# A change to a kernel

A Trainium2 kernel in raw Bass. Each change is traced through the code before it is run; then its result is given, and at the end why.

## The inputs

From the reference program:

~~~python
D_MODEL = 1024
BATCH = 1
SEQ = 256
DEPTH = 1
DEC_BATCH = 1
DEC_SEQ = 2048
PAST_LEN = 512
GRID_W = 64
H_RET = 4
HD_RET = 128
W_RET = H_RET * HD_RET
H_ML = 4
HD_ML = 128
W_ML = H_ML * HD_ML
MIX_W = W_RET + W_ML
N_DIR = 2
IN_COLS = 4 * W_RET + 4 * W_ML + 2 * N_DIR * H_ML
D_FF = 4 * D_MODEL
CHUNK = 128
CONV_W = 3
EPS = 1e-6
ROPE_BASE = 10000.0
F32 = jnp.float32
kernel_name = 'bidir_retention_mlstm_hybrid_dit_step'
_drawn_inputs = setup_inputs
def setup_inputs(seed: int = 0) -> dict:
    key = jax.random.key(seed)
    ks = jax.random.split(key, 26)
    def nrm(k, shape, s):
        return jax.random.normal(k, shape, F32) * s
    hidx = jnp.arange(H_RET, dtype=F32)
    gam = 1.0 - 2.0 ** (-5.0 - hidx)
    base_logit = jnp.log(gam) - jnp.log1p(-gam)
    f_bias = jnp.linspace(3.0, 6.0, H_ML, dtype=F32)
    i_b = nrm(ks[16], (DEPTH, N_DIR, 1, H_ML), 0.1)
    f_b = f_bias + nrm(ks[17], (DEPTH, N_DIR, 1, H_ML), 0.1)
    return {
        'x_prompt': nrm(ks[0], (BATCH, SEQ, D_MODEL), 1.0),
        'x_sample': nrm(ks[1], (DEC_BATCH, DEC_SEQ, D_MODEL), 1.0),
        'state_ret': nrm(ks[2], (DEC_BATCH, DEPTH, N_DIR, H_RET, HD_RET, HD_RET), 0.5),
        'state_mlstm_C': nrm(ks[3], (DEC_BATCH, DEPTH, N_DIR, H_ML, HD_ML, HD_ML), 0.5),
        'state_mlstm_n': nrm(ks[4], (DEC_BATCH, DEPTH, N_DIR, H_ML, HD_ML), 0.5),
        'state_mlstm_m': nrm(ks[5], (DEC_BATCH, DEPTH, N_DIR, H_ML), 0.5),
        'c': nrm(ks[6], (DEC_BATCH, D_MODEL), 1.0),
        'c_ctx': nrm(ks[7], (D_MODEL,), 1.0),
        'w_ada': nrm(ks[8], (DEPTH, D_MODEL, 6 * D_MODEL), 0.5 * D_MODEL ** -0.5),
        'b_ada': nrm(ks[9], (DEPTH, 6 * D_MODEL), 0.1),
        'norm1_g': 1.0 + nrm(ks[10], (DEPTH, D_MODEL), 0.05),
        'norm2_g': 1.0 + nrm(ks[11], (DEPTH, D_MODEL), 0.05),
        'w_in': nrm(ks[12], (DEPTH, D_MODEL, IN_COLS), D_MODEL ** -0.5),
        'conv_w': nrm(ks[13], (DEPTH, CONV_W, 2 * W_ML), CONV_W ** -0.5),
        'ret_decay_logit': base_logit + nrm(ks[14], (DEPTH, N_DIR, H_RET), 0.1),
        'mlstm_gate_bias': jnp.concatenate([i_b, f_b], axis=2),
        'ret_gn_g': 1.0 + nrm(ks[18], (DEPTH, W_RET), 0.05),
        'mlstm_gn_g': 1.0 + nrm(ks[19], (DEPTH, W_ML), 0.05),
        'w_out': nrm(ks[20], (DEPTH, MIX_W, D_MODEL), MIX_W ** -0.5),
        'w_ff1': nrm(ks[21], (DEPTH, D_MODEL, D_FF), D_MODEL ** -0.5),
        'w_ff2': nrm(ks[22], (DEPTH, D_FF, D_MODEL), D_FF ** -0.5),
        'final_g': 1.0 + nrm(ks[23], (D_MODEL,), 0.05),
    }
def setup_inputs(seed=0):
    import zlib
    import numpy as np
    out = dict(_drawn_inputs(seed))
    spreads = {}
    factors = {'state_ret': 4.597,
     'state_mlstm_C': 4.732,
     'state_mlstm_n': 8.0,
     'state_mlstm_m': 8.0,
     'ret_gn_g': 8.0,
     'mlstm_gn_g': 8.0,
     'norm2_g': 4.447}
    for name, (base, spread) in spreads.items():
        noise = np.random.default_rng([zlib.crc32(name.encode()), seed]).standard_normal(out[name].shape)
        drawn = base * np.exp(spread * noise) if base else spread * noise
        out[name] = __import__('jax').numpy.asarray(drawn.astype(out[name].dtype))
    for name, factor in factors.items():
        out[name] = (out[name] * factor).astype(out[name].dtype)
    return out
~~~

## The kernel

This version passes the check below. Parts that the changes do not touch are left out, as marked.

~~~python
from contextlib import ExitStack
import concourse.bass as bass
from concourse import mybir
# ... lines 4 to 9 stand in the diff
KT = D // P
HEADS = 4
HD = 128
W = HEADS * HD
AUG = HD + 1
CTX = 256
LAT = 2048
CTX_TILES = CTX // P
TILES = (CTX + LAT) // P
PAIRS = TILES // 2
TOKENS = CTX + LAT
FF = 4 * D
FF_CHUNKS = FF // P
BLK = 512
MOD = 6 * D
EPS = 1e-6
# ... lines 26 to 28 left out
ROWS = 8
FAR = 1e30
def over_tiles(engine, body):
    for j in range(2):
        body(0, j, 0)
    with engine.Fori(1, PAIRS) as pair:
        for j in range(2):
            body(pair, j, 1)
def build(nc, a, out):
    with ExitStack() as ctx:
        def dram(name, shape):
            return nc.dram_tensor(name, shape, F32).ap()
        s = {
            "mod": dram("mod_rows", [2, MOD]),
            "qkv": dram("qkv_rows", [TOKENS, 4 * W]),
            "mqk": dram("mqk_rows", [TOKENS + 4, 2 * W]),
            "mqk2": dram("conv_rows", [TOKENS, 2 * W]),
            "gate": dram("gate_rows_out", [TOKENS, D]),
            "rows": dram("scalar_rows", [5 * ROWS, TOKENS]),
            "mdec": dram("backward_decays", [TILES, HEADS]),
# ... lines 49 to 55 stand in the diff
            def sb(name, shape):
                return c2.enter_context(nc.sbuf_tensor(name, shape, F32))
            keep = {
                "ident": ident,
                "grows": sb("grows", [P, TOKENS]),
                "mret": sb("mret", [P, HEADS, P]),
                "qdec": sb("qdec", [P, 2, HEADS, P]),
# ... lines 63 to 67 left out
            gate_rows(nc, a, s, keep, out)
            backward_scan(nc, a, s, keep, out)
            forward_scan(nc, a, s, keep, out)
        keep = {"ident": ident}
        output(nc, a, s, keep)
        mlp(nc, a, s, keep, out)
class Scope:
# ... lines 75 to 82 stand in the diff
        self.sems.append(self.nc.alloc_semaphore(name=f"{self.name}_{name}"))
        return self.sems[-1]
# ... lines 85 to 90 stand in the diff
    with ExitStack() as ctx:
        m = Scope(nc, ctx, "mod")
        cond = m.sb("cond", [P, 2, KT])
        sig = m.sb("sig", [P, 2, KT])
        act_c = m.sb("act", [P, 2, KT])
        w = m.sb("w", [P, RING, KT, BLK])
        bias = m.sb("bias", [2, RING, BLK])
        row = m.sb("row", [2, 2, BLK])
        acc = m.ps("acc", [P, 2, BLK])
        cond_loaded, sig_done, silu_done = m.sem("cond_loaded"), m.sem("sig_done"), m.sem("silu_done")
        w_loaded = [m.sem(f"w_loaded{j}") for j in range(RING)]
        product, row_ready = m.sem("product"), m.sem("row_ready")
        row_stored = [m.sem(f"row_stored{j}") for j in range(2)]
        ident_loaded = m.sem("ident_loaded")
        w_ada = a["w_ada"][0].rearrange("(p k) n -> p k n", k=KT)
        block = ctx.enter_context(nc.Block())
# ... lines 107 to 113 left out
        def _(sp):
            sp.dma_start(cond[:, 0, :], a["c_ctx"].rearrange("(p k) -> p k", k=KT)).then_inc(cond_loaded, 16)
            sp.dma_start(cond[:, 1, :], a["c"][0].rearrange("(p k) -> p k", k=KT)).then_inc(cond_loaded, 16)
            sp.dma_start(keep["ident"][:, :], a["ident"]).then_inc(ident_loaded, 16)
            def load(r, j):
                n = r * RING + j
                if not (isinstance(r, int) and r == 0):
                    sp.wait_ge(row_ready, n - RING + 1)
                sp.dma_start(w[:, j, :, :], w_ada[:, :, bass.ts(n, BLK)]).then_inc(w_loaded[j], 16)
                sp.dma_start(bias[:, j, :], a["b_ada"][0:1, bass.ts(n, BLK)].to_broadcast([2, BLK])
                             ).then_inc(w_loaded[j], 16)
            over_blocks(sp, load)
            sp.wait_ge(ident_loaded, 16)
        @block.scalar
        def _(act):
            act.wait_ge(cond_loaded, 32)
            act.activation(sig[:, :, :], cond[:, :, :], ACT.Sigmoid).then_inc(sig_done, 1)
        @block.tensor
        def _(pe):
            pe.wait_ge(silu_done, 1)
            def multiply(r, j):
                n = r * RING + j
                pe.wait_ge(w_loaded[j], 32 * (r + 1))
                if not (isinstance(r, int) and n < 2):
                    pe.wait_ge(row_ready, n - 1)
                for k in range(KT):
                    last = pe.matmul(acc[0:2, j % 2, :], act_c[:, :, k], w[:, j, k, :], start=(k == 0), stop=(k == KT - 1))
                last.then_inc(product, 1)
            over_blocks(pe, multiply)
        @block.vector
        def _(dve):
            dve.wait_ge(sig_done, 1)
            dve.tensor_tensor(act_c[:, :, :], cond[:, :, :], sig[:, :, :], ALU.mult).then_inc(silu_done, 1)
            def add_bias(r, j):
                n = r * RING + j
                dve.wait_ge(product, n + 1)
                if not (isinstance(r, int) and n < 2):
                    dve.wait_ge(row_stored[j % 2], 16 * (2 * r + j // 2))
                dve.tensor_tensor(row[:, j % 2, :], acc[0:2, j % 2, :], bias[:, j, :], ALU.add).then_inc(row_ready, 1)
            over_blocks(dve, add_bias)
        @block.gpsimd
        def _(pool):
            def store(r, j):
                n = r * RING + j
                pool.wait_ge(row_ready, n + 1)
                pool.dma_start(s["mod"][:, bass.ts(n, BLK)], row[:, j % 2, :]).then_inc(row_stored[j % 2], 16)
            over_blocks(pool, store)
            for j in range(2):
                pool.wait_ge(row_stored[j], 16 * NB // 2)
# ... lines 163 to 167 left out
def projection(nc, a, s, keep):
    NB = 8
    ident = keep["ident"]
    with ExitStack() as ctx:
# ... lines 172 to 177 left out
        hT = m.sb("hT", [P, 2, KT, P])
# ... lines 179 to 183 left out
        scale = m.sb("scale", [P, D])
        rope = m.sb("rope", [P, 2, 2, HD // 2])
        turn = m.sb("turn", [P, 2, HEADS, HD // 2])
        junk = m.sb("junk", [P, D])
        ssq = m.sb("ssq", [P, 2])
        mean = m.sb("mean", [P, 2])
        rstd = m.sb("rstd", [P, 2])
        power = m.sb("power", [P, 1])
        zrow = m.sb("zrow", [4, 2 * W])
        acc = m.ps("acc", [P, 4, BLK])
        tps = m.ps("tps", [P, KT, P])
        gps = m.ps("gps", [P, BLK])
        w_loaded = [m.sem(f"w_loaded{n}") for n in range(NB)]
        wg_loaded, gb_loaded = m.sem("wg_loaded"), m.sem("gb_loaded")
        gb_zero, wg_zero, wg_ready = m.sem("gb_zero"), m.sem("wg_zero"), m.sem("wg_ready")
        mod_loaded, gnorm_loaded = m.sem("mod_loaded"), m.sem("gnorm_loaded")
        scale_ready = m.sem("scale_ready")
        x_loaded = [m.sem(f"x_loaded{j}") for j in range(2)]
        ssq_ready, mean_ready, rstd_ready = m.sem("ssq_ready"), m.sem("mean_ready"), m.sem("rstd_ready")
        scaled, h_ready = m.sem("scaled"), m.sem("h_ready")
        transposed, hT_ready = m.sem("transposed"), m.sem("hT_ready")
        product, gate_product = m.sem("product"), m.sem("gate_product")
# ... lines 206 to 212 left out
        power_ready = m.sem("power_ready")
        block = ctx.enter_context(nc.Block())
# ... lines 215 to 218 left out
            def load(pair, j, seq):
                t = 2 * pair + j
                if seq == 1:
                    sp.wait_ge(transposed, t - 1)
                src = a["x_sample"][0, bass.ts(t - CTX_TILES, P), :] if seq else a["x_prompt"][0, bass.ts(t, P), :]
                sp.dma_start(x[:, j, :], src).then_inc(x_loaded[j], 16)
                if seq:
                    sp.wait_ge(staged[1], t - 1)
                    sp.dma_start(rope[:, j, :, :], a["rope"][bass.ts(t - CTX_TILES, P), :, :]).then_inc(x_loaded[j], 16)
# ... lines 228 to 423 left out
def gate_rows(nc, a, s, keep, out):
    G = 64
# ... lines 426 to 435 left out
        final = m.sb("final", [G, 4, TILES, P])
# ... lines 437 to 449 left out
        block = ctx.enter_context(nc.Block())
# ... lines 451 to 459 left out
        def _(sp):
            sp.dma_start(logit[:, :], a["ret_decay_logit"].rearrange("o d h -> o (d h)").to_broadcast([P, 8])
                         ).then_inc(loaded, 16)
            sp.dma_start(shapes[:, :, :], a["shapes"]).then_inc(loaded, 16)
            sp.dma_start(cols[:, :], a["cols"]).then_inc(loaded, 16)
            sp.wait_ge(m_zero, 1)
            for d in range(2):
                sp.dma_start(m_in[32 * d:32 * d + 4, CTX_TILES:CTX_TILES + 1],
                             a["state_mlstm_m"][0, 0, d, :].rearrange("(h o) -> h o", o=1)).then_inc(m_loaded, 16)
# ... lines 469 to 562 left out
        def _(pool):
            pool.memset(m_in[:, :], 0.0).then_inc(m_zero, 1)
            pool.wait_ge(dve_step, DV_FINAL + 3 + 5)
            for kind, src in ((U, ping), (EN, pong), (WE, cum_b), (MX, logi), (WI, logf)):
                for d in range(2):
                    at = kind * ROWS + 4 * d
                    pool.dma_start(s["rows"][at:at + 4, :], src[32 * d:32 * d + 4, :, :].rearrange("p c t -> p (c t)")
                                   ).then_inc(stored, 16)
            for d in range(2):
                pool.dma_start(out["m"][0, 0, d, :].rearrange("(h o) -> h o", o=1), m_ctx[32 * d:32 * d + 4, :]
                               ).then_inc(stored, 16)
            pool.dma_start(s["mdec"].rearrange("c (h o) -> h c o", o=1), logf[32:36, :, 0:1], allow_slow_non_contiguous=True
                           ).then_inc(stored, 16)
            pool.wait_ge(stored, 13 * 16)
# ... lines 577 to 594 left out
        at = slice(W + h * AUG, W + (h + 1) * AUG)
        last = dve.scalar_tensor_tensor(out=new[:, at], in0=old[:, at], scalar=mdec(h),
                                        in1=kv_ml(h), op0=ALU.mult, op1=ALU.add)
# ... lines 598 to 626 left out
        block = ctx.enter_context(nc.Block())
# ... lines 628 to 660 left out
        def _(act):
            def silu(pair, j, seq):
                r = 2 * pair + j
                act.wait_ge(conv_sum, r + 1)
                if seq:
                    act.wait_ge(q_ready, r - 1)
                act.activation(sig[:, j, :], xs[:, j, 1, :], ACT.Sigmoid).then_inc(sig_ready, 1)
            over_tiles(act, silu)
# ... lines 669 to 754 left out
def forward_scan(nc, a, s, keep, out):
    ident = keep["ident"]
    with ExitStack() as ctx:
# ... lines 758 to 780 left out
        mean = m.sb("mean", [P, 8])
        var = m.sb("var", [P, 8])
        rstd = m.sb("rstd", [P, 8])
        power = m.sb("power", [P, 8])
# ... lines 785 to 802 left out
        squared, normed, y_ready = m.sem("squared"), m.sem("normed"), m.sem("y_ready")
        y_stored = [m.sem(f"y_stored{j}") for j in range(2)]
        zeroed, cached, ctx_stored = m.sem("zeroed"), m.sem("cached"), m.sem("ctx_stored")
        power_ready = m.sem("power_ready")
        block = ctx.enter_context(nc.Block())
# ... lines 808 to 867 left out
        def _(pe):
            def chunk_step(pair, j, seq):
# ... lines 870 to 896 left out
                for d in range(2):
                    for h in range(HEADS):
                        at = slice(W + h * AUG, W + (h + 1) * AUG)
                        pe.matmul(num(d, h), aml[:, d, h, :], v1[:, j, h, :], start=True, stop=False)
                        last = pe.matmul(num(d, h), mlq(d, h), (state if d == 0 else bst)[:, j, at],
# ... lines 902 to 905 left out
                for h in range(HEADS):
                    at = slice(h * HD, (h + 1) * HD)
                    pe.matmul(sc[:, 0, at], kret[:, at], qkv[:, j, 2, at], start=True, stop=True)
                for h in range(HEADS):
                    last = pe.matmul(kvm(h), kml[:, h * HD:(h + 1) * HD], v1[:, j, h, :], start=True, stop=True)
# ... lines 911 to 913 left out
        def _(dve):
# ... lines 915 to 917 left out
            def chunk_step(pair, j, seq):
# ... lines 919 to 924 left out
                for d in range(2):
                    for h in range(HEADS):
                        last = dve.scalar_tensor_tensor(out=wts[:, d, h, :], in0=wide[:, j, 0, 4 * d + h, :],
# ... lines 928 to 941 left out
                for d in range(2):
                    last = dve.tensor_tensor(aml[:, d, :, :], sc[:, 1, :].rearrange("p (h t) -> p h t", h=HEADS),
# ... lines 944 to 957 left out
                for d, dst in ((0, o[:, HEADS:2 * HEADS, :]), (1, hb[:, :, :])):
                    last = dve.tensor_tensor(dst.rearrange("p (b g) e -> p b g e", g=2), head_sum(d),
                                             den2[:, 4 * d:4 * d + 4].rearrange("p (b g o) -> p b g o", g=2, o=1)
                                             .to_broadcast([P, 2, 2, HD]), ALU.mult)
                last.then_inc(h_part, 1)
                dve.wait_ge(h_part, c + 1)
                dve.tensor_tensor(o[:, HEADS:2 * HEADS, :], o[:, HEADS:2 * HEADS, :], hb[:, :, :], ALU.add).then_inc(o_ready, 1)
# ... lines 965 to 972 left out
                dve.tensor_reduce(mean[:, :], o[:, :, :], AX_X, ALU.add).then_inc(norm_step, 1)
                dve.wait_ge(norm_step, 5 * c + 1)
                dve.tensor_scalar(mean[:, :], mean[:, :], 1.0 / HD, None, ALU.mult).then_inc(norm_step, 1)
                dve.wait_ge(norm_step, 5 * c + 2)
                wide_mean = mean[:, :].rearrange("p (h o) -> p h o", o=1).to_broadcast([P, 2 * HEADS, HD])
                dve.tensor_tensor(o[:, :, :], o[:, :, :], wide_mean, ALU.subtract).then_inc(centred, 1)
                dve.wait_ge(squared, c + 1)
                dve.wait_ge(centred, c + 1)
                dve.tensor_reduce(var[:, :], y[:, j, :].rearrange("p (h e) -> p h e", e=HD), AX_X, ALU.add).then_inc(norm_step, 1)
                dve.wait_ge(norm_step, 5 * c + 3)
                dve.tensor_scalar(var[:, :], var[:, :], 1.0 / HD, EPS, ALU.mult, ALU.add).then_inc(norm_step, 1)
                dve.wait_ge(norm_step, 5 * c + 5)
                wide_std = rstd[:, :].rearrange("p (h o) -> p h o", o=1).to_broadcast([P, 2 * HEADS, HD])
                dve.tensor_tensor(y[:, j, :].rearrange("p (h e) -> p h e", e=HD), o[:, :, :], wide_std, ALU.mult).then_inc(normed, 1)
                dve.wait_ge(normed, c + 1)
                dve.tensor_tensor(y[:, j, :], y[:, j, :], gate[:, j, :], ALU.mult).then_inc(y_ready, 1)
            over_tiles(dve, chunk_step)
        @block.gpsimd
        def _(pool):
            for j in range(2):
                last = pool.memset(v1[:, j, :, HD:AUG], 1.0)
            last.then_inc(ones_ready, 1)
            pool.memset(power[:, :], -0.5).then_inc(power_ready, 1)
            pool.wait_ge(power_ready, 1)
            def chunk_step(pair, j, seq):
# ... lines 998 to 1000 left out
                pool.tensor_tensor(kret[:, :].rearrange("p (h e) -> p h e", h=HEADS),
                                   qkv[:, j, 1, :].rearrange("p (h e) -> p h e", h=HEADS),
                                   keep["kdec"][:, 0:4].rearrange("p (h o) -> p h o", o=1).to_broadcast([P, HEADS, HD]),
                                   ALU.mult).then_inc(kret_ready, 1)
                pool.wait_ge(cols_ready, c + 1)
                pool.tensor_tensor(kml[:, :].rearrange("p (h e) -> p h e", h=HEADS),
                                   qk[:, j, W:2 * W].rearrange("p (h e) -> p h e", h=HEADS),
                                   cols[:, WE, 0:4].rearrange("p (h o) -> p h o", o=1).to_broadcast([P, HEADS, HD]),
                                   ALU.mult).then_inc(kml_ready, 1)
                pool.wait_ge(norm_step, 5 * c + 4)
                pool.tensor_tensor(rstd[:, :], var[:, :], power[:, :], ALU.pow).then_inc(norm_step, 1)
                pool.wait_ge(y_ready, c + 1)
                pool.dma_start(s["y"][bass.ts(c, P), :], y[:, j, :]).then_inc(y_stored[j], 16)
            over_tiles(pool, chunk_step)
            for j in range(2):
                pool.wait_ge(y_stored[j], 16 * PAIRS)
def output(nc, a, s, keep):
# ... lines 1018 to 1030 stand in the diff
        gain = m.sb("gain", [P, D])
        junk = m.sb("junk", [P, D])
        ssq = m.sb("ssq", [P, 2])
        rstd = m.sb("rstd", [P, 2])
        mean = m.sb("mean", [P, 2])
        power = m.sb("power", [P, 1])
# ... lines 1037 to 1045 stand in the diff
        x1_stored = [m.sem(f"x1_stored{j}") for j in range(2)]
        hT_stored = [m.sem(f"hT_stored{j}") for j in range(2)]
        power_ready = m.sem("power_ready")
        block = ctx.enter_context(nc.Block())
        @block.sync
        def _(sp):
            def load(pair, j, seq):
                t = 2 * pair + j
                if seq:
                    sp.wait_ge(x1_ready, t - 1)
                sp.dma_start(y[:, j, :], s["y"][bass.ts(t, P), :]).then_inc(loaded[j], 16)
                src = a["x_sample"][0, bass.ts(t - CTX_TILES, P), :] if seq else a["x_prompt"][0, bass.ts(t, P), :]
                sp.dma_start(x[:, j, :], src).then_inc(loaded[j], 16)
            for j in range(2):
# ... lines 1060 to 1066 stand in the diff
                                 ).then_inc(mod_loaded, 16)
            sp.dma_start(gain[:, :], a["norm2_g"].to_broadcast([P, D])).then_inc(mod_loaded, 16)
            with sp.Fori(1, PAIRS) as pair:
                for j in range(2):
                    load(pair, j, 1)
        @block.scalar
        def _(act):
            def tile_step(pair, j, seq):
# ... lines 1075 to 1117 stand in the diff
                                         op0=ALU.add, op1=ALU.mult).then_inc(scale_ready, 1)
# ... lines 1119 to 1125 stand in the diff
                dve.tensor_tensor(x1[:, j, :], acc[:, j, :, :].rearrange("p n c -> p (n c)"), g1[:, seq, :], ALU.mult
                                  ).then_inc(gated, 1)
                dve.wait_ge(gated, t + 1)
                dve.wait_ge(loaded[j], 32 * (pair + 1))
                dve.tensor_tensor(x1[:, j, :], x1[:, j, :], x[:, j, :], ALU.add).then_inc(x1_ready, 1)
                dve.wait_ge(ssq_ready, t + 1)
                dve.tensor_scalar(mean[:, j:j + 1], ssq[:, j:j + 1], 1.0 / D, EPS, ALU.mult, ALU.add).then_inc(rstd_step, 1)
                dve.wait_ge(rstd_step, 2 * t + 2)
                if seq:
                    dve.wait_ge(h_T, t - 1)
                dve.scalar_tensor_tensor(out=h[:, j, :], in0=x1[:, j, :], scalar=rstd[:, j:j + 1], in1=scale[:, seq, :],
# ... lines 1137 to 1142 stand in the diff
            pool.memset(power[:, :], -0.5).then_inc(power_ready, 1)
            pool.wait_ge(power_ready, 1)
            def store(pair, j, seq):
                t = 2 * pair + j
                pool.wait_ge(x1_ready, t + 1)
# ... lines 1148 to 1325 stand in the diff
        "b_ada", "norm1_g", "norm2_g", "w_in", "conv_w", "ret_decay_logit", "mlstm_gate_bias", "ret_gn_g", "mlstm_gn_g",
        "w_out", "w_ff1", "w_ff2", "final_g"]
_OUTS = [("y_p", (1, 256, 1024)), ("y_s", (1, 2048, 1024)), ("ret", (1, 1, 2, 4, 128, 128)), ("C", (1, 1, 2, 4, 128, 128)),
         ("n", (1, 1, 2, 4, 128)), ("m", (1, 1, 2, 4))]
def shape_constants():
    import numpy as np
    i = np.arange(128, dtype=np.float32)
# ... lines 1333 to 1337 left out
    rows = np.arange(2048, dtype=np.float32) // 64
    grid_cols = np.arange(2048, dtype=np.float32) % 64
# ... lines 1340 to 1359 left out
~~~

## The check

Each version is built for the chip and then run in the instruction-level simulator with its race detector on. The run must end, and the outputs must be finite and agree with the reference within bounds. A version can fail by a data race, a semaphore race, a deadlock, NaN or inf, wrong values, a read of memory that it has not written, or a refusal by the build. The simulator fills memory that was never written with NaN and refuses most reads of bytes that still belong to an earlier tile.

## Change 1, to the kernel above

~~~diff
--- before.py
+++ after.py
@@ -4,6 +4,7 @@
 ALU = mybir.AluOpType
 ACT = mybir.ActivationFunctionType
 F32 = mybir.dt.float32
+F32R = mybir.dt.float32r
 AX_X = mybir.AxisListType.X
 P = 128
 D = 1024
@@ -49,7 +50,7 @@
             "bst": dram("backward_states", [TILES, P, STATE]),
             "y": dram("mixed_rows", [TOKENS, D]),
             "x1": dram("residual_rows", [TOKENS, D]),
-            "h2T": dram("mlp_in", [P, KT, TOKENS]),
+            "h2T": dram("mlp_in", [P, 2, KT, TOKENS]),
         }
         ident = ctx.enter_context(nc.sbuf_tensor("ident", [P, P], F32))
         with ExitStack() as c2:
@@ -75,8 +76,8 @@
     def __init__(self, nc, ctx, name):
         self.nc, self.ctx, self.name, self.sems = nc, ctx, name, []
         ctx.callback(self.close)
-    def sb(self, name, shape):
-        return self.ctx.enter_context(self.nc.sbuf_tensor(f"{self.name}_{name}", shape, F32))
+    def sb(self, name, shape, dtype=F32):
+        return self.ctx.enter_context(self.nc.sbuf_tensor(f"{self.name}_{name}", shape, dtype))
     def ps(self, name, shape):
         return self.ctx.enter_context(self.nc.psum_tensor(f"{self.name}_{name}", shape, F32))
     def sem(self, name):
@@ -85,6 +86,12 @@
     def close(self):
         self.nc.clear_and_free_semaphores(self.sems)
         self.nc.all_engine_barrier()
+def product(pe, acc, n, left, right):
+    for k in range(n):
+        pe.matmul(acc, left(1, k), right(0, k), start=(k == 0), stop=False)
+        pe.matmul(acc, left(0, k), right(1, k), start=False, stop=False)
+        last = pe.matmul(acc, left(0, k), right(0, k), start=False, stop=(k == n - 1))
+    return last
 def modulation(nc, a, s, keep):
     NB = MOD // BLK
     RING = 4
@@ -1018,13 +1025,14 @@
     ident = keep["ident"]
     with ExitStack() as ctx:
         m = Scope(nc, ctx, "out")
-        w = m.sb("w", [P, KT, D])
+        w = m.sb("w", [P, 2, KT, D], F32R)
+        raw = m.sb("raw", [P, KT, BLK])
         y = m.sb("y", [P, 2, D])
         x = m.sb("x", [P, 2, D])
-        yT = m.sb("yT", [P, 2, KT, P])
+        yT = m.sb("yT", [P, 2, 2, KT, P], F32R)
         x1 = m.sb("x1", [P, 2, D])
         h = m.sb("h", [P, 2, D])
-        hT = m.sb("hT", [P, 2, KT, P])
+        hT = m.sb("hT", [P, 2, 2, KT, P], F32R)
         g1 = m.sb("g1", [P, 2, D])
         shift = m.sb("shift", [P, 2, D])
         scale = m.sb("scale", [P, 2, D])
@@ -1037,9 +1045,10 @@
         yT_ps = m.ps("yT_ps", [P, KT, P])
         hT_ps = m.ps("hT_ps", [P, KT, P])
         acc = m.ps("acc", [P, 2, 2, BLK])
+        w_hi, w_lo, yT_lo, hT_lo = m.sem("w_hi"), m.sem("w_lo"), m.sem("yT_lo"), m.sem("hT_lo")
         w_loaded, mod_loaded, scale_ready = m.sem("w_loaded"), m.sem("mod_loaded"), m.sem("scale_ready")
         loaded = [m.sem(f"loaded{j}") for j in range(2)]
-        y_T, yT_ready, product = m.sem("y_T"), m.sem("yT_ready"), m.sem("product")
+        y_T, yT_ready, product_done = m.sem("y_T"), m.sem("yT_ready"), m.sem("product_done")
         gated, x1_ready, ssq_ready = m.sem("gated"), m.sem("x1_ready"), m.sem("ssq_ready")
         rstd_step, scaled, h_ready = m.sem("rstd_step"), m.sem("scaled"), m.sem("h_ready")
         h_T, hT_ready = m.sem("h_T"), m.sem("hT_ready")
@@ -1060,7 +1069,8 @@
                 load(0, j, 0)
             w_out = a["w_out"][0].rearrange("(k p) n -> p k n", p=P)
             for n in range(2):
-                sp.dma_start(w[:, :, n * BLK:(n + 1) * BLK], w_out[:, :, n * BLK:(n + 1) * BLK]).then_inc(w_loaded, 16)
+                sp.wait_ge(w_lo, n)
+                sp.dma_start(raw[:, :, :], w_out[:, :, n * BLK:(n + 1) * BLK]).then_inc(w_loaded, 16)
             for seq in range(2):
                 for dst, at in ((g1, 2), (shift, 3), (scale, 4)):
                     sp.dma_start(dst[:, seq, :], s["mod"][seq:seq + 1, at * D:(at + 1) * D].to_broadcast([P, D])
@@ -1075,43 +1085,49 @@
                 t = 2 * pair + j
                 act.wait_ge(y_T, t + 1)
                 if seq:
-                    act.wait_ge(product, t - 1)
-                act.activation(yT[:, j, :, :], yT_ps[:, :, :], ACT.Copy).then_inc(yT_ready, 1)
+                    act.wait_ge(product_done, t - 1)
+                act.activation(yT[:, j, 0, :, :], yT_ps[:, :, :], ACT.Copy).then_inc(yT_ready, 1)
                 act.wait_ge(x1_ready, t + 1)
                 act.wait_ge(ssq_ready, t)
                 if seq:
                     act.wait_ge(rstd_step, 2 * (t - 1))
                 act.activation(junk[:, :], x1[:, j, :], ACT.Square, accum_out=ssq[:, j:j + 1]).then_inc(ssq_ready, 1)
                 act.wait_ge(h_T, t + 1)
-                act.wait_ge(hT_stored[j], 16 * pair)
-                act.activation(hT[:, j, :, :], hT_ps[:, :, :], ACT.Copy).then_inc(hT_ready, 1)
+                act.wait_ge(hT_stored[j], 32 * pair)
+                act.activation(hT[:, j, 0, :, :], hT_ps[:, :, :], ACT.Copy).then_inc(hT_ready, 1)
+            for n in range(2):
+                act.wait_ge(w_loaded, 16 * (n + 1))
+                act.activation(w[:, 0, :, n * BLK:(n + 1) * BLK], raw[:, :, :], ACT.Copy).then_inc(w_hi, 1)
             over_tiles(act, tile_step)
         @block.tensor
         def _(pe):
-            pe.wait_ge(w_loaded, 32)
+            pe.wait_ge(w_lo, 2)
             def tile_step(pair, j, seq):
                 t = 2 * pair + j
                 pe.wait_ge(loaded[j], 32 * (pair + 1))
-                pe.wait_ge(yT_ready, t)
+                pe.wait_ge(yT_lo, t)
                 for k in range(KT):
                     last = pe.transpose(yT_ps[:, k, :], y[:, j, k * P:(k + 1) * P], ident[:, :])
                 last.then_inc(y_T, 1)
-                pe.wait_ge(yT_ready, t + 1)
+                pe.wait_ge(yT_lo, t + 1)
                 if seq:
                     pe.wait_ge(gated, t - 1)
                 for n in range(2):
-                    for k in range(KT):
-                        last = pe.matmul(acc[:, j, n, :], yT[:, j, k, :], w[:, k, n * BLK:(n + 1) * BLK],
-                                         start=(k == 0), stop=(k == KT - 1))
-                last.then_inc(product, 1)
+                    last = product(pe, acc[:, j, n, :], KT, lambda part, k: yT[:, j, part, k, :],
+                                   lambda part, k: w[:, part, k, n * BLK:(n + 1) * BLK])
+                last.then_inc(product_done, 1)
                 pe.wait_ge(h_ready, t + 1)
-                pe.wait_ge(hT_ready, t)
+                pe.wait_ge(hT_lo, t)
                 for k in range(KT):
                     last = pe.transpose(hT_ps[:, k, :], h[:, j, k * P:(k + 1) * P], ident[:, :])
                 last.then_inc(h_T, 1)
             over_tiles(pe, tile_step)
         @block.vector
         def _(dve):
+            for n in range(2):
+                dve.wait_ge(w_hi, n + 1)
+                at = slice(n * BLK, (n + 1) * BLK)
+                dve.tensor_tensor(w[:, 1, :, at], raw[:, :, :], w[:, 0, :, at].bitcast(F32), ALU.subtract).then_inc(w_lo, 1)
             dve.wait_ge(mod_loaded, 7 * 16)
             for seq in range(2):
                 dve.scalar_tensor_tensor(out=scale[:, seq, :], in0=scale[:, seq, :], scalar=1.0, in1=gain[:, :],
@@ -1119,7 +1135,10 @@
             dve.wait_ge(scale_ready, 2)
             def tile_step(pair, j, seq):
                 t = 2 * pair + j
-                dve.wait_ge(product, t + 1)
+                dve.wait_ge(yT_ready, t + 1)
+                dve.tensor_tensor(yT[:, j, 1, :, :], yT_ps[:, :, :], yT[:, j, 0, :, :].bitcast(F32), ALU.subtract
+                                  ).then_inc(yT_lo, 1)
+                dve.wait_ge(product_done, t + 1)
                 dve.wait_ge(x1_stored[j], 16 * pair)
                 if seq:
                     dve.wait_ge(h_ready, t - 1)
@@ -1137,6 +1156,9 @@
                                          op0=ALU.mult, op1=ALU.mult).then_inc(scaled, 1)
                 dve.wait_ge(scaled, t + 1)
                 dve.tensor_tensor(h[:, j, :], h[:, j, :], shift[:, seq, :], ALU.add).then_inc(h_ready, 1)
+                dve.wait_ge(hT_ready, t + 1)
+                dve.tensor_tensor(hT[:, j, 1, :, :], hT_ps[:, :, :], hT[:, j, 0, :, :].bitcast(F32), ALU.subtract
+                                  ).then_inc(hT_lo, 1)
             over_tiles(dve, tile_step)
         @block.gpsimd
         def _(pool):
@@ -1148,178 +1170,230 @@
                 pool.dma_start(s["x1"][bass.ts(t, P), :], x1[:, j, :]).then_inc(x1_stored[j], 16)
                 pool.wait_ge(rstd_step, 2 * t + 1)
                 pool.tensor_tensor(rstd[:, j:j + 1], mean[:, j:j + 1], power[:, 0:1], ALU.pow).then_inc(rstd_step, 1)
-                pool.wait_ge(hT_ready, t + 1)
-                pool.dma_start(s["h2T"][:, :, bass.ts(t, P)], hT[:, j, :, :]).then_inc(hT_stored[j], 16)
+                pool.wait_ge(hT_lo, t + 1)
+                for part in range(2):
+                    pool.dma_start(s["h2T"][:, part, :, bass.ts(t, P)], hT[:, j, part, :, :].bitcast(F32)).then_inc(hT_stored[j], 16)
             over_tiles(pool, store)
             for j in range(2):
                 pool.wait_ge(x1_stored[j], 16 * PAIRS)
-                pool.wait_ge(hT_stored[j], 16 * PAIRS)
+                pool.wait_ge(hT_stored[j], 32 * PAIRS)
 def mlp(nc, a, s, keep, out):
-    BLOCKS = [(at, min(BLK, TOKENS - at)) for at in range(0, TOKENS, BLK)]
-    NBL = len(BLOCKS)
+    HALF = TILES // 2
+    HT = HALF * P
+    BLOCKS = 3
+    SIZE = HT // BLOCKS
+    PB = SIZE // P
+    CHUNK_PAIRS = FF_CHUNKS // 2
     with ExitStack() as ctx:
         m = Scope(nc, ctx, "mlp")
-        hT = m.sb("hT", [P, KT, TOKENS])
-        total = m.sb("total", [P, TILES, D])
-        w1 = m.sb("w1", [P, 2, KT, P])
-        w2 = m.sb("w2", [P, 2, D])
-        fT = m.sb("fT", [P, 2, TOKENS])
-        up = m.ps("up", [P, 2, BLK])
+        hT = m.sb("hT", [P, 2, KT, HT], F32R)
+        total = m.sb("total", [P, HALF, D])
+        raw1 = m.sb("raw1", [P, 2, KT, P])
+        raw2 = m.sb("raw2", [P, 2, D])
+        w1 = m.sb("w1", [P, 2, 2, KT, P], F32R)
+        w2 = m.sb("w2", [P, 2, 2, D], F32R)
+        rel = m.sb("rel", [P, 2, SIZE])
+        sq = m.sb("sq", [P, 2, SIZE])
+        fT = m.sb("fT", [P, 2, 2, HT], F32R)
+        x1 = m.sb("x1", [P, 2, D])
+        g2 = m.sb("g2", [P, D])
+        gain = m.sb("gain", [P, D])
+        ssq = m.sb("ssq", [P, 2])
+        mean = m.sb("mean", [P, 2])
+        rstd = m.sb("rstd", [P, 2])
+        power = m.sb("power", [P, 1])
+        up = m.ps("up", [P, BLOCKS, BLK])
         down = m.ps("down", [P, 4, BLK])
-        hT_loaded = [m.sem(f"hT_loaded{i}") for i in range(NBL)]
+        hT_loaded = [m.sem(f"hT_loaded{i}") for i in range(BLOCKS)]
         w_loaded = [m.sem(f"w_loaded{j}") for j in range(2)]
-        total_zero = m.sem("total_zero")
-        up_done, relu_done, squared = m.sem("up_done"), m.sem("relu_done"), m.sem("squared")
+        w_hi, w_lo = m.sem("w_hi"), m.sem("w_lo")
+        up_done, relu_done, sq_ready, f_hi, f_lo = (m.sem(n) for n in ("up_done", "relu_done", "sq_ready", "f_hi", "f_lo"))
         down_done, added = m.sem("down_done"), m.sem("added")
+        g2_loaded, gain_loaded, power_ready = m.sem("g2_loaded"), m.sem("gain_loaded"), m.sem("power_ready")
+        gated, x2_ready, ssq_ready = m.sem("gated"), m.sem("x2_ready"), m.sem("ssq_ready")
+        mean_ready, rstd_ready, y_ready = m.sem("mean_ready"), m.sem("rstd_ready"), m.sem("y_ready")
+        x1_loaded = [m.sem(f"x1_loaded{j}") for j in range(2)]
+        y_stored = [m.sem(f"y_stored{j}") for j in range(2)]
         w_ff1 = a["w_ff1"][0].rearrange("(k p) f -> p k f", p=P)
         w_ff2 = a["w_ff2"][0]
-        matmuls = ctx.enter_context(ExitStack())
-        block = matmuls.enter_context(nc.Block())
-        def bank(j, i):
-            return (NBL * j + i) % 2
-        def over_chunks(engine, body):
+        block = ctx.enter_context(nc.Block())
+        def down_bank(j, t, n):
+            return (2 * HALF * j + 2 * t + n) % 4
+        def over_chunks(engine, half, body):
+            lead = half * CHUNK_PAIRS
             for j in range(2):
-                body(0, j)
-            with engine.Fori(1, FF_CHUNKS // 2) as pair:
+                body(lead, j, half)
+            with engine.Fori(lead + 1, lead + CHUNK_PAIRS) as pair:
                 for j in range(2):
-                    body(pair, j)
+                    body(pair, j, half)
         @block.sync
         def _(sp):
-            def load(pair, j):
+            def load_w(pair, j, half):
                 f = 2 * pair + j
-                if not isinstance(pair, int):
-                    sp.wait_ge(down_done, 2 * TILES * (f - 1))
-                sp.dma_start(w1[:, j, :, :], w_ff1[:, :, bass.ts(f, P)]).then_inc(w_loaded[j], 16)
-                sp.dma_start(w2[:, j, :], w_ff2[bass.ts(f, P), :]).then_inc(w_loaded[j], 16)
-            load(0, 0)
-            for i, (at, size) in enumerate(BLOCKS):
-                sp.dma_start(hT[:, :, at:at + size], s["h2T"][:, :, at:at + size]).then_inc(hT_loaded[i], 16)
-            load(0, 1)
-            with sp.Fori(1, FF_CHUNKS // 2) as pair:
-                for j in range(2):
-                    load(pair, j)
+                at = f - half * FF_CHUNKS
+                if not (isinstance(pair, int) and pair == 0):
+                    sp.wait_ge(w_lo, 2 * (f - 1))
+                sp.dma_start(raw1[:, j, :, :], w_ff1[:, :, bass.ts(at, P)]).then_inc(w_loaded[j], 16)
+                sp.dma_start(raw2[:, j, :], w_ff2[bass.ts(at, P), :]).then_inc(w_loaded[j], 16)
+            def load_x1(t):
+                if t >= 2:
+                    sp.wait_ge(y_stored[t % 2], 16 * (t // 2))
+                sp.dma_start(x1[:, t % 2, :], s["x1"][t * P:(t + 1) * P, :]).then_inc(x1_loaded[t % 2], 16)
+            sp.dma_start(gain[:, :], a["final_g"].rearrange("(o n) -> o n", o=1).to_broadcast([P, D])).then_inc(gain_loaded, 16)
+            for half in range(2):
+                lead = half * CHUNK_PAIRS
+                if half:
+                    sp.wait_ge(up_done, BLOCKS * FF_CHUNKS)
+                for i in range(BLOCKS):
+                    for part in range(2):
+                        sp.dma_start(hT[:, part, :, i * SIZE:(i + 1) * SIZE].bitcast(F32),
+                                     s["h2T"][:, part, :, half * HT + i * SIZE:half * HT + (i + 1) * SIZE]
+                                     ).then_inc(hT_loaded[i], 16)
+                    if i == 0:
+                        load_w(lead, 0, half)
+                load_w(lead, 1, half)
+                for i in range(2):
+                    load_x1(half * HALF + i)
+                with sp.Fori(lead + 1, lead + CHUNK_PAIRS) as pair:
+                    for j in range(2):
+                        load_w(pair, j, half)
+                for t in range(half * HALF, (half + 1) * HALF):
+                    if t == CTX_TILES:
+                        sp.wait_ge(gated, CTX_TILES)
+                    if t in (0, CTX_TILES):
+                        seq = int(t == CTX_TILES)
+                        sp.dma_start(g2[:, :], s["mod"][seq:seq + 1, 5 * D:6 * D].to_broadcast([P, D])).then_inc(g2_loaded, 16)
+                    if t + 2 < (half + 1) * HALF:
+                        load_x1(t + 2)
         @block.scalar
         def _(act):
-            def activate(pair, j):
+            def activate(pair, j, half):
                 f = 2 * pair + j
-                for i, (at, size) in enumerate(BLOCKS):
-                    q = NBL * f + i
+                for i in range(BLOCKS):
+                    q = BLOCKS * f + i
+                    b = (BLOCKS * j + i) % 2
+                    ahead = not (isinstance(pair, int) and q < 2)
                     act.wait_ge(up_done, q + 1)
-                    if not isinstance(pair, int) and i == 0:
-                        act.wait_ge(down_done, 2 * TILES * (f - 1))
-                    act.activation(fT[:, j, at:at + size], up[:, bank(j, i), 0:size], ACT.Relu
-                                   ).then_inc(relu_done, 1)
+                    if ahead:
+                        act.wait_ge(f_hi, q - 1)
+                    act.activation(rel[:, b, :], up[:, i, 0:SIZE], ACT.Relu).then_inc(relu_done, 1)
+                    if ahead:
+                        act.wait_ge(f_lo, q - 1)
                     act.wait_ge(relu_done, q + 1)
-                    act.activation(fT[:, j, at:at + size], fT[:, j, at:at + size], ACT.Square).then_inc(squared, 1)
-            over_chunks(act, activate)
+                    act.activation(sq[:, b, :], rel[:, b, :], ACT.Square).then_inc(sq_ready, 1)
+                    if i == 0 and not (isinstance(pair, int) and f < 2):
+                        act.wait_ge(down_done, 2 * HALF * (f - 1))
+                    act.activation(fT[:, j, 0, i * SIZE:(i + 1) * SIZE], rel[:, b, :], ACT.Square).then_inc(f_hi, 1)
+            for half in range(2):
+                over_chunks(act, half, activate)
+                for t in range(half * HALF, (half + 1) * HALF):
+                    act.wait_ge(x2_ready, t + 1)
+                    if t:
+                        act.wait_ge(ssq_ready, t)
+                    if t >= 2:
+                        act.wait_ge(mean_ready, t - 1)
+                    act.activation(total[:, t % HALF, :], x1[:, t % 2, :], ACT.Square, accum_out=ssq[:, t % 2:t % 2 + 1]
+                                   ).then_inc(ssq_ready, 1)
         @block.tensor
         def _(pe):
-            def multiply(pair, j):
+            def multiply(pair, j, half):
                 f = 2 * pair + j
-                pe.wait_ge(w_loaded[j], 32 * (pair + 1))
-                for i, (at, size) in enumerate(BLOCKS):
-                    q = NBL * f + i
+                pe.wait_ge(w_lo, 2 * f + 1)
+                for i in range(BLOCKS):
                     if isinstance(pair, int) and j == 0:
-                        pe.wait_ge(hT_loaded[i], 16)
-                    if not (isinstance(pair, int) and q < 2):
-                        pe.wait_ge(relu_done, q - 1)
-                    for k in range(KT):
-                        last = pe.matmul(up[:, bank(j, i), 0:size], w1[:, j, k, :], hT[:, k, at:at + size],
-                                         start=(k == 0), stop=(k == KT - 1))
+                        pe.wait_ge(hT_loaded[i], 32 * (half + 1))
+                    if not (isinstance(pair, int) and f == 0):
+                        pe.wait_ge(relu_done, BLOCKS * (f - 1) + i + 1)
+                    last = product(pe, up[:, i, 0:SIZE], KT, lambda part, k: w1[:, j, part, k, :],
+                                   lambda part, k: hT[:, part, k, i * SIZE:(i + 1) * SIZE])
                     last.then_inc(up_done, 1)
-                for t in range(TILES):
-                    if t * P % BLK == 0:
-                        pe.wait_ge(squared, NBL * f + t * P // BLK + 1)
+                pe.wait_ge(w_lo, 2 * f + 2)
+                for t in range(HALF):
+                    if t % PB == 0:
+                        pe.wait_ge(f_lo, BLOCKS * f + t // PB + 1)
                     for n in range(2):
-                        q = 2 * TILES * f + 2 * t + n
+                        q = 2 * HALF * f + 2 * t + n
                         if not (isinstance(pair, int) and q < 4):
                             pe.wait_ge(added, q - 3)
-                        pe.matmul(down[:, (2 * t + n) % 4, :], fT[:, j, t * P:(t + 1) * P], w2[:, j, n * BLK:(n + 1) * BLK],
-                                  start=True, stop=True).then_inc(down_done, 1)
-            over_chunks(pe, multiply)
+                        last = product(pe, down[:, down_bank(j, t, n), :], 1, lambda part, k: fT[:, j, part, t * P:(t + 1) * P],
+                                       lambda part, k: w2[:, j, part, n * BLK:(n + 1) * BLK])
+                        last.then_inc(down_done, 1)
+            for half in range(2):
+                over_chunks(pe, half, multiply)
         @block.vector
         def _(dve):
-            dve.wait_ge(total_zero, 1)
-            def add(pair, j):
+            def add(pair, j, half):
                 f = 2 * pair + j
-                for t in range(TILES):
+                first = isinstance(pair, int) and pair == half * CHUNK_PAIRS and j == 0
+                for i in range(BLOCKS):
+                    q = BLOCKS * f + i
+                    b = (BLOCKS * j + i) % 2
+                    dve.wait_ge(f_hi, q + 1)
+                    at = slice(i * SIZE, (i + 1) * SIZE)
+                    dve.tensor_tensor(fT[:, j, 1, at], sq[:, b, :], fT[:, j, 0, at].bitcast(F32), ALU.subtract).then_inc(f_lo, 1)
+                for t in range(HALF):
                     for n in range(2):
-                        q = 2 * TILES * f + 2 * t + n
+                        q = 2 * HALF * f + 2 * t + n
                         dst = total[:, t, n * BLK:(n + 1) * BLK]
                         dve.wait_ge(down_done, q + 1)
-                        if not (isinstance(pair, int) and f == 0):
-                            dve.wait_ge(added, q - 2 * TILES + 1)
-                        dve.tensor_tensor(dst, dst, down[:, (2 * t + n) % 4, :], ALU.add).then_inc(added, 1)
-            over_chunks(dve, add)
+                        if first:
+                            dve.tensor_copy(dst, down[:, down_bank(j, t, n), :]).then_inc(added, 1)
+                        else:
+                            dve.wait_ge(added, q - 2 * HALF + 1)
+                            dve.tensor_tensor(dst, dst, down[:, down_bank(j, t, n), :], ALU.add).then_inc(added, 1)
+            def finish(t):
+                j = t % 2
+                f = total[:, t % HALF, :]
+                if t in (0, CTX_TILES):
+                    dve.wait_ge(g2_loaded, 16 * (1 + int(t == CTX_TILES)))
+                dve.tensor_tensor(f, f, g2[:, :], ALU.mult).then_inc(gated, 1)
+                dve.wait_ge(gated, t + 1)
+                dve.wait_ge(x1_loaded[j], 16 * (t // 2 + 1))
+                dve.tensor_tensor(x1[:, j, :], x1[:, j, :], f, ALU.add).then_inc(x2_ready, 1)
+            def scale(t):
+                j = t % 2
+                dve.wait_ge(ssq_ready, t + 1)
+                dve.tensor_scalar(mean[:, j:j + 1], ssq[:, j:j + 1], 1.0 / D, EPS, ALU.mult, ALU.add).then_inc(mean_ready, 1)
+                dve.wait_ge(rstd_ready, t + 1)
+                dve.wait_ge(x2_ready, t + 1)
+                dve.scalar_tensor_tensor(out=x1[:, j, :], in0=x1[:, j, :], scalar=rstd[:, j:j + 1], in1=gain[:, :],
+                                         op0=ALU.mult, op1=ALU.mult).then_inc(y_ready, 1)
+            dve.wait_ge(gain_loaded, 16)
+            for half in range(2):
+                over_chunks(dve, half, add)
+                dve.wait_ge(added, 2 * HALF * FF_CHUNKS * (half + 1))
+                first, end = half * HALF, (half + 1) * HALF
+                finish(first)
+                for t in range(first, end):
+                    if t + 1 < end:
+                        finish(t + 1)
+                    scale(t)
         @block.gpsimd
         def _(pool):
-            pool.memset(total[:, :, :], 0.0).then_inc(total_zero, 1)
-        matmuls.close()
-        final = ctx.enter_context(nc.Block())
-        flat = hT[:, :, :].rearrange("p k t -> p (k t)")
-        x1 = flat[:, 0:2 * D].rearrange("p (j n) -> p j n", j=2)
-        g2 = flat[:, 2 * D:4 * D].rearrange("p (j n) -> p j n", j=2)
-        gain = flat[:, 4 * D:5 * D]
-        junk = flat[:, 5 * D:6 * D]
-        ssq = flat[:, 6 * D:6 * D + 2]
-        rstd = flat[:, 6 * D + 2:6 * D + 4]
-        mean = flat[:, 6 * D + 4:6 * D + 6]
-        power = flat[:, 6 * D + 6:6 * D + 7]
-        power_ready = m.sem("power_ready")
-        mod_loaded, gated, x2_ready, ssq_ready = m.sem("mod_loaded"), m.sem("gated"), m.sem("x2_ready"), m.sem("ssq_ready")
-        rstd_step, y_ready = m.sem("rstd_step"), m.sem("y_ready")
-        x1_loaded = [m.sem(f"x1_loaded{j}") for j in range(2)]
-        y_stored = [m.sem(f"y_stored{j}") for j in range(2)]
-        @final.sync
-        def _(sp):
-            for seq in range(2):
-                sp.dma_start(g2[:, seq, :], s["mod"][seq:seq + 1, 5 * D:6 * D].to_broadcast([P, D])).then_inc(mod_loaded, 16)
-            sp.dma_start(gain, a["final_g"].rearrange("(o n) -> o n", o=1).to_broadcast([P, D])).then_inc(mod_loaded, 16)
-            def load(pair, j, seq):
-                t = 2 * pair + j
-                if seq:
-                    sp.wait_ge(y_stored[j], 16 * pair)
-                sp.dma_start(x1[:, j, :], s["x1"][bass.ts(t, P), :]).then_inc(x1_loaded[j], 16)
-            over_tiles(sp, load)
-        @final.scalar
-        def _(act):
-            def square(pair, j, seq):
-                t = 2 * pair + j
-                act.wait_ge(x2_ready, t + 1)
-                act.wait_ge(ssq_ready, t)
-                if seq:
-                    act.wait_ge(rstd_step, 2 * (t - 1))
-                act.activation(junk, x1[:, j, :], ACT.Square, accum_out=ssq[:, j:j + 1]).then_inc(ssq_ready, 1)
-            over_tiles(act, square)
-        @final.vector
-        def _(dve):
-            dve.wait_ge(mod_loaded, 48)
-            def tile_step(pair, j, seq):
-                t = 2 * pair + j
-                f = total[:, bass.ds(t, 1), :].rearrange("p o n -> p (o n)")
-                dve.tensor_tensor(f, f, g2[:, seq, :], ALU.mult).then_inc(gated, 1)
-                dve.wait_ge(gated, t + 1)
-                dve.wait_ge(x1_loaded[j], 16 * (pair + 1))
-                dve.tensor_tensor(x1[:, j, :], x1[:, j, :], f, ALU.add).then_inc(x2_ready, 1)
-                dve.wait_ge(ssq_ready, t + 1)
-                dve.tensor_scalar(mean[:, j:j + 1], ssq[:, j:j + 1], 1.0 / D, EPS, ALU.mult, ALU.add).then_inc(rstd_step, 1)
-                dve.wait_ge(rstd_step, 2 * t + 2)
-                dve.wait_ge(x2_ready, t + 1)
-                dve.scalar_tensor_tensor(out=x1[:, j, :], in0=x1[:, j, :], scalar=rstd[:, j:j + 1], in1=gain,
-                                         op0=ALU.mult, op1=ALU.mult).then_inc(y_ready, 1)
-            over_tiles(dve, tile_step)
-        @final.gpsimd
-        def _(pool):
+            def split_w(pair, j, half):
+                f = 2 * pair + j
+                ahead = not (isinstance(pair, int) and f < 2)
+                pool.wait_ge(w_loaded[j], 32 * (pair + 1))
+                for i, (raw, parts) in enumerate(((raw1[:, j, :, :].rearrange("p k n -> p (k n)"),
+                                                   w1[:, j, :, :, :].rearrange("p c k n -> p c (k n)")),
+                                                  (raw2[:, j, :], w2[:, j, :, :]))):
+                    if ahead:
+                        pool.wait_ge(up_done if i == 0 else down_done, (BLOCKS if i == 0 else 2 * HALF) * (f - 1))
+                    pool.tensor_copy(parts[:, 0, :], raw).then_inc(w_hi, 1)
+                    pool.wait_ge(w_hi, 2 * f + i + 1)
+                    pool.tensor_tensor(parts[:, 1, :], raw, parts[:, 0, :].bitcast(F32), ALU.subtract).then_inc(w_lo, 1)
             pool.memset(power[:, :], -0.5).then_inc(power_ready, 1)
             pool.wait_ge(power_ready, 1)
-            def store(pair, j, seq):
-                t = 2 * pair + j
-                pool.wait_ge(rstd_step, 2 * t + 1)
-                pool.tensor_tensor(rstd[:, j:j + 1], mean[:, j:j + 1], power[:, 0:1], ALU.pow).then_inc(rstd_step, 1)
-                pool.wait_ge(y_ready, t + 1)
-                dst = out["y_s"][0, bass.ts(t - CTX_TILES, P), :] if seq else out["y_p"][0, bass.ts(t, P), :]
-                pool.dma_start(dst, x1[:, j, :]).then_inc(y_stored[j], 16)
-            over_tiles(pool, store)
+            for half in range(2):
+                over_chunks(pool, half, split_w)
+                for t in range(half * HALF, (half + 1) * HALF):
+                    j = t % 2
+                    pool.wait_ge(mean_ready, t + 1)
+                    pool.tensor_tensor(rstd[:, j:j + 1], mean[:, j:j + 1], power[:, 0:1], ALU.pow).then_inc(rstd_ready, 1)
+                    pool.wait_ge(y_ready, t + 1)
+                    dst = out["y_p"][0, t * P:(t + 1) * P, :] if t < CTX_TILES else \
+                        out["y_s"][0, (t - CTX_TILES) * P:(t - CTX_TILES + 1) * P, :]
+                    pool.dma_start(dst, x1[:, j, :]).then_inc(y_stored[j], 16)
             for j in range(2):
                 pool.wait_ge(y_stored[j], 16 * PAIRS)
 _INS = ["x_prompt", "x_sample", "state_ret", "state_mlstm_C", "state_mlstm_n", "state_mlstm_m", "c", "c_ctx", "w_ada",
~~~

### Trace

1. Hunks in diff order.
   - Header: adds `F32R`. `h2T` becomes [P, 2, KT, TOKENS]. `Scope.sb` takes a dtype. A module-level `product` issues three matmuls per k.
   - `output` buffers: `w`, `yT`, `hT` become two-part F32R, and `raw` is added. New semaphores are `w_hi`, `w_lo`, `yT_lo`, `hT_lo`; the old semaphore becomes `product_done`.
   - `output` engines: SP stages w_out through `raw`. ACT writes the high parts and DVE the low parts. PE waits on the `_lo` semaphores. Pool stores two parts, so `hT_stored` counts 32 per pair.
   - `mlp`: rewritten in two halves of 9 tiles, with 3 column blocks of 384. Pool splits weights, ACT makes relu and squares, DVE splits and adds. The finish (g2, x1, norm, store) now sits in the same block after each half. New buffers are `rel`, `sq`, `raw1`, `raw2`, `x1`, `g2`, `gain` and the statistics. `up` has 3 banks and `down` 4.

2. Name `product`: modulation and projection assign a local `product` semaphore, which only shadows the function there. `output` assigns `product_done` and `mlp` assigns nothing by that name, so both reach the function. Its flags open with start at k=0 and close at k=n-1, and for n=1 the first matmul starts and the third stops. One group covers one bank region, so this is sound.

3. Space. In `mlp`, per partition: hT 73728, total 36864, raw1+raw2 16384, w1+w2 32768, rel+sq 6144, fT 18432, x1 8192, g2+gain 8192. With about 540 bytes for ident and the statistics, that is about 201.2 thousand bytes, against about 208 KiB usable. PSUM takes 7 banks. In `output` the sum is about 180 thousand bytes with 8 banks, as before. Both fit.

4. Is `raw` overwritten too early in `output`? The n=1 load waits `w_lo` >= 1. DVE raises that after `w_hi` >= 1, so both readers of chunk 0 are done. PE starts at `w_lo` >= 2. Closed.

5. `yT_ps` and `hT_ps` now have two readers, ACT then DVE. DVE waits `yT_ready` t+1, so ACT has finished in that bank, and PE waits `yT_lo` t before the next transposes. The `hT_ps` chain has the same form through `hT_ready` and `hT_lo`. ACT waits `hT_stored[j]` >= 32*pair before writing hT, and DVE follows ACT. No overlap remains.

6. Order in `output` at tile 0: PE transposes y, ACT copies, DVE subtracts, and PE multiplies. DVE then gates, ACT squares, Pool raises to the power, and DVE scales. PE transposes h, ACT copies, DVE subtracts, Pool stores. Each wait names an earlier item, so no cycle arises here.

7. Legality: DVE subtracts take at most one PSUM input. Pool touches only SBUF. The DMAs on F32R buffers bitcast them to F32, so they do not cast; the Trainium skill says a float32r destination always casts, and that a cast needs the GpSimd queue. Whether the builder objects to a DMA-filled F32R operand is not stated by the Trainium skill.

8. `mlp` main loop. `load_w` at f=2 waits `w_lo` >= 2, which is both splits of chunk 0. At f=32 (half 1, lead 16) it waits 62, covering chunk 30, and `at` is 0. At the last f=63 it waits 124. Pool waits `w_loaded[j]` >= 32*(pair+1) and rewrites w1 after `up_done` 3*(f-1) and w2 after `down_done` 18*(f-1). The waits on `w_lo`, `up_done` and `down_done` all name chunk f-2.

9. `up[:, i]` is rewritten after `relu_done` 3*(f-1)+i+1, the relu of the same bank one chunk earlier. `down_bank` adds 18*j; the omitted 36*pair is a multiple of 4, so it equals q mod 4, and `added` >= q-3 frees bank q-4. The `rel`/`sq` slot is 3*j+i mod 2, and 6*pair is even, so slots match q. DVE reads `sq` after `f_hi` q+1, issued behind the `sq` write on ACT, whose queue is strict FIFO by the PSUM page of the Trainium skill. These close.

10. hT in half 1 reloads after `up_done` >= 96 = 3*32, the whole of half 0, and PE then waits `hT_loaded[i]` >= 64. Closed.

11. Finish of half 0. The single `g2` holds row 0 for tiles 0 and 1 and must be reloaded for tile 2 (CTX_TILES = 256/128 = 2). Can SP reach that reload? SP's lines per t are the g2 load if t is 0 or 2, then `load_x1(t + 2)`, which does `sp.wait_ge(y_stored[t % 2], 16 * (t // 2))`.
    - t=0: g2 is loaded, giving `g2_loaded` 16. Then `load_x1(2)` waits `y_stored[0]` >= 16.
    - t=1: `load_x1(3)` waits `y_stored[1]` >= 16.
    - t=2: waits `gated` >= 2, then loads g2, giving `g2_loaded` 32.

12. DVE over the same stretch: `finish(0)`, then `finish(1)`, `scale(0)`, then `finish(2)`, `scale(1)`. `finish(0)` and `finish(1)` use x1 tiles 0 and 1, already loaded. `scale(0)` makes `y_ready` 1, Pool stores tile 0, and `y_stored[0]` reaches 16. SP's t=0 wait passes, x1 tile 2 loads, and SP moves to t=1.

13. At t=1 SP needs `y_stored[1]` >= 16. Its first increment is Pool's store of tile 1, behind `y_ready` >= 2. Only `scale(1)` makes that second increment, and DVE issues `scale(1)` after `finish(2)`. `finish(2)` begins with `dve.wait_ge(g2_loaded, 16 * (1 + 1))`, needing 32. The sole DMA that brings 32 sits in SP's t=2 trip, behind the t=1 wait.

14. Could another path break the circle? `g2_loaded` has no other incrementer. The two `load_x1` calls before the Fori cover only tiles 0 and 1. Pool stands at `y_ready` >= 2, and ACT at `x2_ready` >= 3. The circle is SP → Pool store of tile 1 → DVE `scale(1)` → DVE `finish(2)` → SP. No timing avoids it, since each engine keeps program order.

15. Weighing: the cycle is certain on every schedule and comes near the middle of `mlp`, after all of `output` and the first half's chunks. Nothing traced before it fails; the one residual is a build refusal over F32R operands, which nothing printed establishes. The forecast is that the run stalls with SP waiting on `y_stored1` and DVE on `g2_loaded`.

Verdict before the run: it deadlocks (chance of passing: 3 in 100).

### Result

The version deadlocked.

~~~text
DeadlockException: Deadlock detected!
simulate(): machine quiescent with 7 timeline(s) still parked — deadlock:
  Core 0: SP waits for PL, PL waits for DVE, DVE waits for SP.
  The program has branches, so an instruction said to be still to come may never run.
  Core 0: SP is stuck at I-3955 (DMACopy, kernel.py:1241): mlp_y_stored1 (Sem126) is 0 and must be >= 16. PL I-6849 (DMACopy, kernel.py:1396) would add 16, but comes 1 instruction after I-6847, where PL is stuck; 8 more instructions would add to it.
  Core 0: PL is stuck at I-6847 (TensorTensor, kernel.py:1392): mlp_mean_ready (Sem120) is 1 and must be >= 2. DVE I-6231 (TensorScalarPtr, kernel.py:1356) would add 1, but comes 3 instructions after I-6226, where DVE is stuck; 16 more instructions would add to it.
  Core 0: DVE is stuck at I-6226 (TensorTensor, kernel.py:1349): mlp_g2_loaded (Sem114) is 16 and must be >= 32. SP I-3957 (DMACopy, kernel.py:1265) would add 16, but comes 1 instruction after I-3955, where SP is stuck.
  Core 0: ACT is stuck at I-4168 (EventSemaphore, just before kernel.py:1295): mlp_x2_ready (Sem118) is 2 and must be >= 3. DVE I-6229 (TensorTensor, kernel.py:1352) would add 1, but comes 2 instructions after I-6226, where DVE is stuck; 15 more instructions would add to it.
  Core 0: PE is stuck at I-5084 (EventSemaphore, just before kernel.py:91): mlp_w_lo (Sem106) is 64 and must be >= 65. PL I-6882 (TensorTensor, kernel.py:1384) would add 1, but comes 18 instructions after I-6847, where PL is stuck; 7 more instructions would add to it.
~~~

## Trying a fix

Steps 11 to 13 found this fault. SP stands at `mlp_y_stored1` 0 of 16, Pool at `mlp_mean_ready` 1 of 2, DVE at `mlp_g2_loaded` 16 of 32. The second `g2` load must precede `load_x1(3)`; its own wait, `gated` >= 2, needs only `finish(0)` and `finish(1)`.

~~~diff
--- before.py
+++ after.py
@@ -1259,8 +1259,8 @@
                         load_w(pair, j, half)
                 for t in range(half * HALF, (half + 1) * HALF):
-                    if t == CTX_TILES:
+                    if t == CTX_TILES - 1:
                         sp.wait_ge(gated, CTX_TILES)
-                    if t in (0, CTX_TILES):
-                        seq = int(t == CTX_TILES)
+                    if t in (0, CTX_TILES - 1):
+                        seq = int(t == CTX_TILES - 1)
                         sp.dma_start(g2[:, :], s["mod"][seq:seq + 1, 5 * D:6 * D].to_broadcast([P, D])).then_inc(g2_loaded, 16)
                     if t + 2 < (half + 1) * HALF:
~~~

SP now reloads `g2` at t=1, after both context tiles are gated and before the wait for the store of tile 1, so `finish(2)`, `scale(1)` and that store can follow. The `g2_loaded` counts stay 16 and 32, and no space is added. Half 1 starts at tile 9: its first loads wait `y_stored[1]` >= 64 and `y_stored[0]` >= 80, matching four and five stores. The remaining risk is a value or race fault in the unreached second half. Chance of passing: 88 in 100.

The patched version passed the check.

The run confirms the cause and, in the simulator, the second half that the deadlock had hidden; the patched version was not run on a chip. The patch cures the fault and gives up nothing: `gated` >= 2 already holds once `load_x1(2)` has passed its `y_stored[0]` wait. "must precede `load_x1(3)`" is too strong. DVE could issue `scale(1)` before `finish(2)` instead, at the price of its lookahead there, or `g2` could get a second row.

## Why change 1 failed

The deciding rule comes from the code: each engine meets its waits in program order, so no timing frees the circle. Before the change `g2` had a row for each `seq`, both were loaded ahead of SP's tile loop, and DVE finished one tile before it began the next, so no reload stood between the `x1` loads. A chip would hang too, as the hang page of the Trainium skill describes for an unsatisfiable set of waits (not run).

The trace in hindsight. Steps 11 to 13 decided it, by setting SP's t=1 `y_stored[1]` wait beside DVE's order of `finish(2)` before `scale(1)`. Step 14 is false where it says "Pool stands at `y_ready` >= 2": Pool meets `mean_ready` >= 2 first and stops there with the value at 1. The circle is unchanged, since `scale(1)` raises both. ACT's place, `x2_ready` >= 3, was right. Step 7's doubt about DMA-filled F32R operands is settled for build and simulator in this kernel only: the patched version passed with them. The byte sums and the counts 62, 124 and 96 recount correctly.

To carry over. When a buffer is reloaded inside a prefetch loop, list the loading queue's earlier waits, and check that the consumer can satisfy them before it needs the reload, with the consumer's own lookahead order written out.
